# A change to a kernel

A Trainium2 kernel in raw Bass. Each change is traced through the code before it is run; then its result is given, and at the end why.

## The inputs

From the reference program:

~~~python
D_MODEL = 1024
BATCH = 1
SEQ = 256
DEPTH = 1
HG_HEADS = 4
HG_HEAD_K = 128
HG_HEAD_V = 128
HG_KEY = HG_HEADS * HG_HEAD_K
HG_VAL = HG_HEADS * HG_HEAD_V
GLA_HEADS = 4
GLA_HEAD_K = 64
GLA_HEAD_V = 128
GLA_KEY = GLA_HEADS * GLA_HEAD_K
GLA_VAL = GLA_HEADS * GLA_HEAD_V
GLA_GATE_RANK = 16
GLA_GATE_NORMALIZER = 16.0
MIX_WIDTH = HG_VAL + GLA_VAL
IN_SPLITS = (HG_KEY, HG_KEY, HG_VAL, HG_VAL, GLA_KEY, GLA_KEY, GLA_VAL, GLA_GATE_RANK, GLA_VAL)
IN_WIDTH = sum(IN_SPLITS)
CHUNK = 64
PEER_HEADS = 8
PEER_N_KEYS = 128
PEER_N_EXPERTS = PEER_N_KEYS * PEER_N_KEYS
PEER_QUERY_DIM = 256
PEER_HALF = PEER_QUERY_DIM // 2
PEER_TOPK = 16
PEER_BLOCK = 128
EPS = 1e-6
N_BRANCH = 4
BRANCH_W = D_MODEL // 2
DN_HEADS = 4
DN_DK = BRANCH_W // DN_HEADS
DN_DV = BRANCH_W // DN_HEADS
DN_CHUNK = 64
CONV_W = 4
GM_GROUPS = 4
GM_CH = BRANCH_W // GM_GROUPS
GM_CHUNK = 128
SW_HEADS = 8
SW_KV_HEADS = 2
SW_HD = BRANCH_W // SW_HEADS
SW_WINDOW = 128
SW_BLOCK = 128
MEM_LEN = 256
def setup_inputs(seed=0):
    out = dict(first_inputs(seed))
    for name, value in second_inputs(seed + 1).items():
        if name != "x":
            out[name + "_2"] = value
    return out
def setup_inputs(seed=0):
    import zlib
    import numpy as np
    out = dict(_drawn_inputs(seed))
    spreads = {}
    factors = {'hg_lower_logits': 4.292,
     'hg_norm_g': 3.03,
     'gla_norm_g': 2.877,
     'norm_mem_2': 6.334,
     'sinks_2': 120.897,
     'dn_norm_2': 4.532,
     'gm_norm_2': 8.0,
     'spatial_b_2': 5.462,
     'norm2_g': 2.878}
    for name, (base, spread) in spreads.items():
        noise = np.random.default_rng([zlib.crc32(name.encode()), seed]).standard_normal(out[name].shape)
        drawn = base * np.exp(spread * noise) if base else spread * noise
        out[name] = __import__('jax').numpy.asarray(drawn.astype(out[name].dtype))
    for name, factor in factors.items():
        out[name] = (out[name] * factor).astype(out[name].dtype)
    return out
~~~

## The kernel

This version passes the check below. Parts that the changes do not touch are left out, as marked.

~~~python
import concourse.bass as bass
from concourse import mybir
from contextlib import ExitStack
F32 = mybir.dt.float32
F32R = mybir.dt.float32r
U32 = mybir.dt.uint32
I32 = mybir.dt.int32
U8 = mybir.dt.uint8
ALU = mybir.AluOpType
ACT = mybir.ActivationFunctionType
AX = mybir.AxisListType
P = 128
D = 1024
T = 256
NT = T // P
KC = D // P
HALF = KC // 2
EPS = 1e-6
TILE = 512
RING = 3
# ... lines 21 to 29 left out
NKEY = 128
# ... lines 31 to 34 left out
GRP = 2 * GT
# ... lines 36 to 50 left out
SH, SHD = 8, 64
XH = 4
HEAD = 128
NBR = 4
MASKED = -1.0e30
# ... lines 56 to 61 stand in the diff
PIECES1 += [f"{name}{s}" for name in ("hi", "gv", "hgate", "ggate", "wo0", "wo1") for s in range(2)]
NP1 = len(PIECES1)
PIECES = PIECES1 + [f"{name}{s}" for name in ("dnq", "dnk", "dnv", "dnz", "gmu", "gmv", "gmz", "swq") for s in range(2)] + ["swkv"]
PIECES += [f"{name}{s}" for name in ("swz", "xmq", "xmz") for s in range(2)]
PIECES += [f"gate{_n}{_h}{_s}" for _n in range(2) for _h in range(2) for _s in range(2)]
for _n in range(NBR):
    PIECES += [f"gate{2 + _n // 2}{_n % 2}{_s}" for _s in range(2)] + [f"up{_n}{_s}" for _s in range(2)]
# ... lines 69 to 80 left out
def build(nc, t, out):
    ctx = ExitStack()
    with ctx:
        def sb(name, shape, dt=F32):
            return ctx.enter_context(nc.sbuf_tensor(name, shape, dt))
        def sem(name):
            return ctx.enter_context(nc.semaphore(name))
# ... lines 88 to 90 left out
        resid = sb("resid", [P, NT, D])
        ident = sb("ident", [P, P])
# ... lines 93 to 98 left out
        mhalf = sb("mhalf", [P, 16])
# ... lines 100 to 102 left out
        big, ring, actT = lease(("big", [P, NKEY * T], F32), ("ring", [P, RING, KC * TILE], F32), ("actT", [P, KC, T], F32))
        yh, _, yl, _, raw, hi, lo, x2 = lease(
# ... lines 105 to 108 left out
        ps = ctx.enter_context(nc.psum_tensor("ps", [P, 8, TILE], F32))
        C_N1, C_N2, C_PRE, C_MEM, C_LOG, C_BG, C_CONV, C_SB = 0, 8, 16, 24, 32, 40, 42, 90
        def arena(base, width):
            at = [0]
# ... lines 113 to 126 left out
        take_small = arena(small[:], 512)
# ... lines 128 to 157 left out
        gate1 = take1(NT, D)
# ... lines 159 to 185 left out
        dve_step = sem("dve_step")
        act_step = sem("act_step")
        sumsq_done = sem("sumsq_done")
        rstd_done = sem("rstd_done")
        scaled_done = sem("scaled_done")
        transposed = sem("transposed")
        actT_done = [sem("actT_by_act"), sem("actT_by_dve")]
# ... lines 193 to 257 left out
        loaded_pieces = [name for name in pieces if name[:2] != "up"]
        load_no = {name: k for k, name in enumerate(loaded_pieces)}
# ... lines 260 to 266 left out
        def piece_loads(name):
            k, s = load_no[name], raw_slot(name)
# ... lines 269 to 275 stand in the diff
            return v.rearrange("p (c n) -> p c n", c=4) if name[:2] == "up" else v
        up_order = [(k % 2, k // 2) for k in range(4)]
# ... lines 278 to 284 left out
        group_no = {g: i for i, g in enumerate(groups1)}
# ... lines 286 to 331 left out
        take2 = arena(big[:], NKEY * T)
        u1 = take2(3108)
        u2 = take2(2048)
        u3 = take2(3072)
        u4 = take2(3072)
        u5 = take2(2048)
# ... lines 338 to 351 stand in the diff
        gm_gain, dn_gain = rows[:, 0:TILE], rows[:, TILE:TILE + P]
        a_log, dt_bias, sinks = rows[:, 640:644], rows[:, 644:648], rows[:, 648:656]
# ... lines 354 to 357 left out
        norm_f = u2[:, 0:D]
# ... lines 359 to 378 left out
        take3 = arena(big[:, 0:17000], 17000)
        take3(NBR * 4 * T)
# ... lines 381 to 391 stand in the diff
        dz = take_small(NT, DH)
        dsp = take_small(NT, DH)
# ... lines 394 to 406 left out
        xmax, xnm, xden, xrec = (take_small(NT, XH) for _ in range(4))
        rows_loaded = sem("rows_loaded")
        up_loaded = sem("up_loaded")
        hg_done = sem("hg_done")
        ba_split = sem("ba_split")
        g2_done = sem("g2_done")
# ... lines 413 to 460 left out
        y_done = [sem(f"y_done{n}") for n in range(NBR)]
# ... lines 462 to 466 left out
        s_masked = sem("sw_masked")
        s_exp = sem("sw_exp")
        s_tr = sem("sw_transposed")
        s_trout = sem("sw_probT")
        so_mm = sem("sw_out")
        xs_mm = sem("xm_scores")
# ... lines 473 to 475 left out
        xs_trout = sem("xm_probT")
        xo_mm = sem("xm_out")
        yT_mm = sem("yT_mm")
        yT_hi = sem("yT_hi")
        yT_done = sem("yT_done")
        up_mm = sem("up_mm")
# ... lines 482 to 488 stand in the diff
                   "gmz0", "gmz1", "swq0", "swq1", "swkv", "swz0", "swz1", "xmq0", "xmq1", "xmz0", "xmz1"]
# ... lines 490 to 496 stand in the diff
        def piece_used(name):
            if name[:2] == "up":
                n, half = int(name[2]), int(name[3])
                return up_mm, 4 * n + max(k for k, (_, h) in enumerate(up_order) if h == half) + 1
            done, number = (group_done, group_no) if piece_no[name] < NP1 else (g2_done, g2_no)
# ... lines 502 to 514 left out
        def _(sp):
            sp.dma_start(resid[:], t["x"].rearrange("b (n p) d -> p (b n) d", p=P)).then_inc(x_then_norm_f_loaded, 16)
# ... lines 517 to 528 left out
            for k, (name, make) in enumerate(tiles1):
# ... lines 530 to 537 left out
                if name == "wq0":
                    sp.wait_ge(transposed, 8)
                    sp.wait_ge(sumsq_done, 6)
# ... lines 541 to 585 left out
            for k in range(NP1 + 2, len(loaded_pieces)):
# ... lines 587 to 589 left out
                    sp.wait_ge(qk_mm, 1)
                    sp.dma_start(mkv, t["mkv_keep"]).then_inc(mkv_moved, 16)
# ... lines 592 to 607 stand in the diff
            def link(ins):
                steps[0] += 1
                ins.then_inc(pool_step, 1)
                pool.wait_ge(pool_step, steps[0])
            def rsqrt(o, m, s, width, n):
                link(pool.tensor_scalar(m, s, 1.0 / width, EPS, ALU.mult, ALU.add))
                return pool.tensor_tensor(o, m, n, ALU.pow)
            pool.memset(ident[:], 0.0).then_inc(pool_step, 1)
            pool.memset(ones, 1.0).then_inc(pool_step, 1)
            pool.memset(mhalf[:], -0.5).then_inc(pool_step, 1)
# ... lines 618 to 626 left out
            for n in range(NT):
                pool.wait_ge(sumsq_done, 1 + n)
                rsqrt(rstd[:, n:n + 1], mean[:, n:n + 1], sumsq[:, n:n + 1], D, mhalf[:, 0:1]).then_inc(rstd_done, 1)
            for l in range(LEVELS):
# ... lines 631 to 639 left out
                pool.tensor_tensor(d[:, :, 0, :], mid, c[:, :, 0, :], ALU.subtract).then_inc(lvl_exponent, 1)
            pool.wait_ge(lvl_scaled, LEVELS - 1)
            last = cum[:, :, P - 1:P].broadcast_to([P, NF, P])
            pool.tensor_tensor(dec[:, 1, :, 0:P], last, cum[:, :, 0:P], ALU.subtract).then_inc(lvl_exponent, 1)
            for n in range(NT):
                pool.wait_ge(osum_done, n + 1)
                rsqrt(rstd_o[:, n], mean_o[:, n], sumsq_o[:, n], P, mhalf[:, 0:HEADS1]).then_inc(orstd_done, 1)
            for n in range(NT):
                pool.wait_ge(sumsq_done, 3 + n)
                rsqrt(rstd_h[:, n:n + 1], mean_h[:, n:n + 1], sumsq_h[:, n:n + 1], D, mhalf[:, 0:1]).then_inc(rstd_done, 1)
            pool.wait_ge(sumsq_done, 6)
            rsqrt(rstd_m, mean_m, sumsq_m, D, mhalf[:, 0:NT]).then_inc(rstd_done, 1)
            pool.wait_ge(x_split, 1)
            pool.tensor_tensor(xl, actT[:], xround, ALU.subtract).then_inc(x_split, 1)
# ... lines 654 to 666 left out
            for n in range(NT):
                f, x, half = slice(n, n + 1), slice(n, n + 1), mhalf[:, 0:1]
                pool.wait_ge(sumsq_done, 6 + 2 * n + 1)
                link(rsqrt(rstd_f[:, f], mean_f[:, f], sumsq_f[:, f], D, half))
                link(pool.tensor_tensor(mean_x[:, x], rstd_f[:, f], rstd_f[:, f], ALU.mult))
                pool.wait_ge(sumsq_done, 6 + 2 * n + 2)
                link(pool.tensor_tensor(sumsq_x[:, x], sumsq_x[:, x], mean_x[:, x], ALU.mult))
                link(rsqrt(rstd_x[:, x], mean_x[:, x], sumsq_x[:, x], D, half))
                pool.tensor_tensor(rstd_x[:, x], rstd_x[:, x], rstd_f[:, f], ALU.mult).then_inc(rstd_done, 1)
            pool.wait_ge(rin_done, 1)
            pool.tensor_tensor(rr.rearrange("p n f -> p (n f)"), rin.rearrange("p n f -> p (n f)"), mhalf[:], ALU.pow).then_inc(rr_done, 1)
            pool.wait_ge(gmv_sq, 2)
            rsqrt(rstd_v, mean_v, sumsq_v, TILE, mhalf[:, 0:NT]).then_inc(gmv_rstd, 1)
            for n in range(NT):
                pool.wait_ge(dosum_done, n + 1)
# ... lines 682 to 688 stand in the diff
            def link(ins):
                steps[0] += 1
                ins.then_inc(act_step, 1)
                act.wait_ge(act_step, steps[0])
# ... lines 693 to 697 left out
            for n in range(NT):
                act.activation(sqtmp[:, n], resid[:, n], ACT.Square, accum_out=sumsq[:, n:n + 1]).then_inc(sumsq_done, 1)
# ... lines 700 to 702 left out
            def copy_out_T(n_before, dst, gcol=None, first=4):
                for c in (2, 3, 6, 7):
                    act.wait_ge(transposed, n_before + c // 2 + 1)
# ... lines 706 to 708 left out
                    else:
                        ins = act.activation(dst[:, c], src, ACT.Copy, scale=cols[:, gcol + c:gcol + c + 1])
                    ins.then_inc(actT_done[0], 1)
            def copy_hi_T(n_before, gcol):
                for c in range(KC):
# ... lines 714 to 724 stand in the diff
                    act.wait_ge(up_loaded, 16 * int(name[2]) + 16)
                else:
# ... lines 727 to 732 left out
            def split_2nd_after(name):
                piece_split_hi(next_piece(name, 2))
# ... lines 735 to 789 left out
            for n in range(NT):
                act.wait_ge(o_done, n + 1)
                act.activation(sqtmp[:, n], ps[:, 4 + 2 * n:6 + 2 * n, :].rearrange("p b n -> p (b n)"), ACT.Square).then_inc(osq_done, 1)
# ... lines 793 to 795 left out
            for n in range(NT):
                act.wait_ge(h_done, 3 + n)
                act.activation(sqtmp[:, n], resid[:, n], ACT.Square, accum_out=sumsq_h[:, n:n + 1]).then_inc(sumsq_done, 1)
            act.wait_ge(mem_loaded, 16)
            act.wait_ge(sumsq_done, 4)
            for n in range(NT):
                act.activation(sqtmp[:, n], memtok[:, n], ACT.Square, accum_out=sumsq_m[:, n:n + 1]).then_inc(sumsq_done, 1)
            copy_out_T(8, actT, C_N2)
            for k in range(2):
                act.wait_ge(actT_done[k], 16)
# ... lines 806 to 819 left out
            act.wait_ge(rstd_done, 5)
            act.wait_ge(sumsq_done, 6)
            for n in range(NT):
                act.activation(memtok[:, n], memtok[:, n], ACT.Copy, scale=rstd_m[:, n:n + 1]).then_inc(mem_scaled, 1)
# ... lines 824 to 830 left out
            for k, c in enumerate(MEM_ORDER):
# ... lines 832 to 834 left out
                act.activation(memT[:, c], ps[:, c // 2, (c % 2) * T:(c % 2 + 1) * T], ACT.Copy, scale=cols[:, C_MEM + c:C_MEM + c + 1]).then_inc(memT_done, 1)
# ... lines 836 to 862 left out
            act.activation(minus_w, chosenT[:, 2], ACT.Copy, scale=-1.0).then_inc(pickT_done, 1)
            act.wait_ge(pickT_done, 3)
            act.wait_ge(mkv_moved, 16)
            def distances(g):
                if g >= GBUF:
                    act.wait_ge(onehot_by_act, g - GBUF + 1)
                act.activation(dist[:, g % GBUF], iota, ACT.Abs, scale=-1.0, bias=chosenT[:, 1, g * GRP:g * GRP + 1]).then_inc(dist_done, 1)
            def hot_row(g):
                act.wait_ge(dist_done, g + 1)
                tok = slice(g * GRP, g * GRP + 1)
                act.activation(hotB[:, g % GBUF, 0], dist[:, g % GBUF], ACT.Relu, scale=minus_w[:, tok], bias=chosenT[:, 2, tok]).then_inc(onehot_by_act, 1)
# ... lines 874 to 929 left out
            for n in range(NT):
                act.wait_ge(peer_out, 2 * n + 2)
                act.activation(probT[:, 512 + n * D:512 + (n + 1) * D], resid[:, n], ACT.Square, accum_out=sumsq_f[:, n:n + 1]).then_inc(sumsq_done, 1)
                act.wait_ge(hg_done, n + 1)
                act.activation(prob[:, n * D:(n + 1) * D], scaled2[:, n], ACT.Square, accum_out=sumsq_x[:, n:n + 1]).then_inc(sumsq_done, 1)
# ... lines 935 to 938 left out
            def from2(g):
                act.wait_ge(g2_done, g2_no[g] + 1)
                return ps[:, g2_bank[g], :]
            def out2(g, dst, func, **kw):
                act.activation(dst, from2(g), func, **kw).then_inc(g2_out, 1)
# ... lines 944 to 946 left out
            for k, name in enumerate(("dnq", "dnk", "dnv")):
                for a in range(2):
                    f = 4 * k + 2 * a
                    act.activation(convin[:, f:f + 2, CONV - 1:], from2(f"{name}{a}").rearrange("p (f t) -> p f t", f=2), ACT.Copy).then_inc(g2_out, 1)
# ... lines 951 to 962 stand in the diff
            act.wait_ge(g2_done, g2_no["ba"] + 1)
            act.activation(flat(ba), ps[:, g2_bank["ba"], 0:2 * TH], ACT.Copy).then_inc(g2_out, 1)
# ... lines 965 to 968 left out
            link(act.activation(flat(dsp), flat(dsp), ACT.Exp, scale=-1.0))
            act.activation(flat(dsp), flat(dsp), ACT.Ln, bias=1.0)
            act.activation(nega, a_log, ACT.Exp).then_inc(dln_done, 1)
            split_2nd_after("gmu0")
# ... lines 973 to 983 left out
            for n in range(NT):
                act.activation(prob[:, n * TILE:(n + 1) * TILE], gv2[:, n], ACT.Square, accum_out=sumsq_v[:, n:n + 1]).then_inc(gmv_sq, 1)
# ... lines 986 to 1000 left out
            split_2nd_after("swkv")
            act.wait_ge(x0_tr, 1)
            act.activation(flat(X), ps[:, 4:6, :].rearrange("p b n -> p (b n)"), ACT.Copy).then_inc(x_done, 1)
            for l in range(1, LEVELS):
# ... lines 1005 to 1007 left out
                if l == 3:
                    for a in range(NT):
                        out2(f"swz{a}", swz[:, a], ACT.Silu)
                if l in (4, 5):
# ... lines 1012 to 1022 stand in the diff
                    if n >= 2:
                        act.wait_ge(up_out, 4 * (n - 2) + up_order.index((tau, h)) + 1)
                    out2(f"gate{n}{h}{tau}", gsb[:, n % 2, 2 * h + tau], ACT.Sigmoid)
            split_2nd_after("gate000")
# ... lines 1027 to 1029 left out
            split_2nd_after("gate001")
            for n in range(NT):
                act.wait_ge(do_mm, n + 1)
                act.activation(prob[:, n * TILE:(n + 1) * TILE], ps[:, 4 + n, :], ACT.Square).then_inc(dosq_done, 1)
# ... lines 1034 to 1042 left out
            def sw_exp(n):
                act.wait_ge(s_masked, n + 1)
                for h in range(SH):
                    act.activation(sw_rows[n][0][:, h], sw_rows[n][0][:, h], ACT.Exp, bias=snm[:, n, h:h + 1], accum_out=sden[:, n, h:h + 1])
                act.activation(ssk[:, n], ssk[:, n], ACT.Exp).then_inc(s_exp, 1)
            def sw_copy_T(n):
                act.wait_ge(s_tr, n + 1)
# ... lines 1050 to 1057 stand in the diff
            split_2nd_after("gate110")
            for n in range(NT):
                pr = prob[:, n * 1024:(n + 1) * 1024].rearrange("p (h j) -> p h j", h=XH)
                act.wait_ge(xs_max, n + 1)
                for h in range(XH):
                    ins = act.activation(pr[:, h], ps[:, 4 + 2 * n + h // 2, (h % 2) * T:(h % 2 + 1) * T], ACT.Exp, scale=HEAD ** -0.5,
                                         bias=xnm[:, n, h:h + 1], accum_out=xden[:, n, h:h + 1])
                ins.then_inc(xs_exp, 1)
            out_gates(1, 1)
            split_2nd_after("gate111")
            for n in range(NT):
# ... lines 1069 to 1098 stand in the diff
            def link(ins):
                steps[0] += 1
                ins.then_inc(dve_step, 1)
                dve.wait_ge(dve_step, steps[0])
            def mark(ins):
                steps[0] += 1
                ins.then_inc(dve_step, 1)
            def wait_marked():
                dve.wait_ge(dve_step, steps[0])
            mark(dve.memset(own, 0.0))
            mark(dve.memset(qd, 0.0))
# ... lines 1110 to 1113 left out
            dve.tensor_tensor(lbe, logit, bcast(lbm, 1, 2), ALU.subtract).then_inc(lb_in_then_sum, 1)
            for n in range(NT):
                dve.wait_ge(rstd_done, 1 + n)
                dve.tensor_scalar(scaled[:, n], resid[:, n], rstd[:, n:n + 1], None, ALU.mult).then_inc(scaled_done, 1)
            dve.wait_ge(params_loaded, 64)
            def copy_out_T(n_before, dst, gcol=None, first=4):
                for c in (0, 1, 4, 5):
                    dve.wait_ge(transposed, n_before + c // 2 + 1)
# ... lines 1122 to 1126 left out
                    ins.then_inc(actT_done[1], 1)
            def copy_lo_T(rounded_before, gcol):
                for c in range(KC):
                    dve.wait_ge(actT_done[0], rounded_before + 2 * (c // 2) + 2)
                    src = ps[:, 4 + c // 2, (c % 2) * T:(c % 2 + 1) * T]
                    dve.scalar_tensor_tensor(xl[:, c], src, cols[:, gcol + c:gcol + c + 1], xh[:, c].bitcast(F32), ALU.mult, ALU.subtract).then_inc(actT_done[1], 1)
            def copy_lo_tiles(rounded_before, *names):
                for n in range(NT):
                    for half in range(2):
                        dve.wait_ge(actT_done[0], rounded_before + 2 * n + half + 1)
                        cut = (slice(None), slice(4 * half, 4 * half + 4), slice(n * P, (n + 1) * P))
                        dve.tensor_tensor(xl[cut], ps[:, 4 + 2 * n + half, :].rearrange("p (c t) -> p c t", c=4), xh[cut].bitcast(F32), ALU.subtract).then_inc(actT_done[1], 1)
                    if n == 0:
                        piece_split_lo(*names)
            def piece_split_lo(*names):
                for name in names:
                    dve.wait_ge(piece_hi, piece_no[name] + 1)
                    dve.tensor_tensor(part_of(lo2, name), raw_piece(name), part_of(hi2, name).bitcast(F32), ALU.subtract).then_inc(piece_lo, 1)
# ... lines 1145 to 1155 left out
            dve.tensor_copy(masks[:, LEVELS], ident[:]).then_inc(masks_done, 1)
# ... lines 1157 to 1167 left out
            dve.tensor_scalar(kF[:, 0:4], gF[:, 0:4], -1.0, 1.0, ALU.mult, ALU.add).then_inc(fgate_done, 1)
# ... lines 1169 to 1174 left out
            for f in range(NF):
                for n in range(NT):
                    tok = slice(n * P, n * P + P)
                    dve.tensor_tensor_scan(cum[:, f, tok], ones, gF[:, f, tok], 0.0, ALU.mult, ALU.add).then_inc(cum_done, 1)
# ... lines 1179 to 1207 left out
            for n in range(NT):
                dve.wait_ge(osq_done, n + 1)
                dve.tensor_reduce(sumsq_o[:, n], sqtmp[:, n].rearrange("p (h v) -> p h v", h=HEADS1), AX.X, ALU.add).then_inc(osum_done, 1)
            wait_marked()
            for n in range(NT):
                dve.wait_ge(orstd_done, n + 1)
                for h in range(HEADS1):
                    dve.scalar_tensor_tensor(mixed[:, n, h * P:(h + 1) * P], ps[:, 4 + 2 * n + h // 4, (h % 4) * P:(h % 4 + 1) * P],
                                             rstd_o[:, n, h:h + 1], gate1[:, n, h * P:(h + 1) * P], ALU.mult, ALU.mult).then_inc(mixed_done, 1)
            copy_lo_tiles(8)
            piece_split_lo("wo10", "wo11")
            for k in range(4):
# ... lines 1220 to 1222 left out
                dve.tensor_tensor(part, part, ps[:, k, :], ALU.add).then_inc(h_done, 1)
            for n in range(NT):
                dve.wait_ge(rstd_done, 3 + n)
                dve.tensor_scalar(scaled_p[:, n], resid[:, n], rstd_h[:, n:n + 1], None, ALU.mult).then_inc(scaled_done, 1)
# ... lines 1227 to 1232 left out
            for r in range(ROUNDS):
# ... lines 1234 to 1279 left out
                if r == ROUNDS - 1:
                    top1 = einv
                    link(dve.tensor_copy(top1, best[:, :, :, 0]))
                    dve.tensor_tensor(best, best, bcast(top1, 3, TOP), ALU.subtract).then_inc(soft_in, 1)
# ... lines 1284 to 1312 left out
            def onehots(g):
# ... lines 1314 to 1317 left out
                for k in range(1, GRP):
                    at = slice(g * GRP + k, g * GRP + k + 1)
# ... lines 1320 to 1340 left out
            def lo_ahead(j):
                dve.wait_ge(hi_done[V], j + 1)
                dve.tensor_tensor(lo[:, V, j % 2], raw[:, U, j % 2], hi[:, V, j % 2].bitcast(F32), ALU.subtract).then_inc(lo_done[V], 1)
# ... lines 1344 to 1350 left out
            def key_lo_ahead(j):
                key_hi, key_lo = key_out(j)
                dve.wait_ge(wh_done, j + 1)
                dve.tensor_tensor(key_lo, act_j, key_hi.bitcast(F32), ALU.subtract).then_inc(wl_done, 1)
# ... lines 1355 to 1375 left out
            for n in range(NT):
                for half in range(2):
                    part = resid[:, n, half * TILE:(half + 1) * TILE]
                    dve.tensor_tensor(part, part, ps[:, 4 + 2 * n + half, :], ALU.add).then_inc(peer_out, 1)
                dve.wait_ge(peer_out, 2 * n + 2)
                dve.wait_ge(x_then_norm_f_loaded, 32)
                dve.tensor_tensor(scaled2[:, n], resid[:, n], norm_f, ALU.mult).then_inc(hg_done, 1)
            dve.wait_ge(hg_done, NT)
            for n in range(NT):
                dve.wait_ge(rstd_done, 6 + n)
# ... lines 1386 to 1391 left out
            dve.tensor_tensor(ba_lo, ba_w, ba_hi.bitcast(F32), ALU.subtract).then_inc(ba_split, 1)
# ... lines 1393 to 1415 left out
            dve.tensor_tensor(dz, ba[:, :, DH:2 * DH], bcast(dt_bias, 1, NT), ALU.add).then_inc(dz_done, 1)
# ... lines 1417 to 1421 left out
            dve.tensor_scalar(rin.rearrange("p n f -> p (n f)"), ps[:, 4, 0:2 * TH], EPS, None, ALU.add).then_inc(rin_done, 1)
# ... lines 1423 to 1435 left out
            dve.tensor_tensor(ekd, gcs[:, 1, 0:DH], gcs[:, 0, 0:DH], ALU.subtract).then_inc(gcs_done, 1)
# ... lines 1437 to 1469 left out
            dve.tensor_tensor(Z, bcast(ident[:], 1, TH), BT, ALU.subtract).then_inc(z0_done, 1)
# ... lines 1471 to 1487 left out
            for l in range(1, LEVELS):
# ... lines 1489 to 1491 left out
                for n in range(NT):
                    part = slice(DH * n, DH * n + DH)
                    dve.wait_ge(pz_mm, NT * (l - 1) + n + 1)
                    if l < LEVELS - 1:
                        dve.tensor_tensor(X[:, part], X[:, part], ps[:, 6 + n, :].rearrange("p (h c) -> p h c", h=DH), ALU.subtract).then_inc(x_done, 1)
                    dve.tensor_tensor(Z[:, part], Z[:, part], ps[:, 4 + n, :].rearrange("p (h c) -> p h c", h=DH), ALU.subtract).then_inc(z_done, 1)
# ... lines 1498 to 1510 left out
            for n in range(NT):
# ... lines 1512 to 1516 left out
                dve.tensor_tensor(gu[:, n], gu[:, n], gz[:, n], ALU.mult).then_inc(y_done[1], 1)
# ... lines 1518 to 1522 left out
            dve.tensor_tensor(vnew, du[:, DH:TH], ps[:, 6, :].rearrange("p (h c) -> p h c", h=DH), ALU.subtract).then_inc(vnew_done, 1)
            piece_split_lo("gate011")
            for n in range(NT):
                dve.wait_ge(dosq_done, n + 1)
                dve.tensor_reduce(sumsq_a[:, n], prob[:, n * TILE:(n + 1) * TILE].rearrange("p (h v) -> p h v", h=DH), AX.X, ALU.add).then_inc(dosum_done, 1)
            wait_marked()
            for n in range(NT):
# ... lines 1530 to 1533 left out
                ins.then_inc(y_done[0], 1)
            piece_split_lo("gate100")
            off = 0
            for n in range(NT):
# ... lines 1538 to 1540 left out
                banks, per = SW_BANKS[n], SH // len(SW_BANKS[n])
                add = window[:, 1] if n == 0 else window.rearrange("p a j -> p (a j)")
# ... lines 1543 to 1550 left out
                dve.tensor_scalar(snm[:, n], smax[:, n], -1.0, None, ALU.mult).then_inc(s_masked, 1)
                piece_split_lo("gate101" if n == 0 else "gate110")
            for n in range(NT):
                dve.wait_ge(s_exp, n + 1)
                link(dve.tensor_tensor(sden[:, n], sden[:, n], ssk[:, n], ALU.add))
                link(dve.reciprocal(srec[:, n], sden[:, n]))
                if n == 0:
                    piece_split_lo("gate111")
                dve.wait_ge(so_mm, n + 1)
                for h in range(SH):
                    part = swz[:, n, h * SHD:(h + 1) * SHD]
                    ins = dve.scalar_tensor_tensor(part, ps[:, 6 + n, h * SHD:(h + 1) * SHD], srec[:, n, h:h + 1], part, ALU.mult, ALU.mult)
                ins.then_inc(y_done[2], 1)
            for n in range(NT):
# ... lines 1565 to 1592 stand in the diff
                    part_sum = merged[:, tau, half * TILE:(half + 1) * TILE]
                    g = gsb[:, n % 2, 2 * half + tau]
                    if n == 0:
                        dve.tensor_tensor(part_sum, g, ps[:, 4 + k, :], ALU.mult).then_inc(up_out, 1)
                    else:
                        link(dve.tensor_tensor(g, g, ps[:, 4 + k, :], ALU.mult))
                        dve.wait_ge(up_out, 4 * (n - 1) + up_order.index((tau, half)) + 1)
# ... lines 1600 to 1614 stand in the diff
                for _ in range(count):
                    pe.matmul(ps[:, bank, 0:P], ident[:], ident[:], start=True, stop=True)
            def transpose_by_tile(src, tile_ready, idle=(0, 0, 0)):
                for n in range(NT):
                    keep_busy(3, idle[n])
                    tile_ready(n)
                    for c in range(KC):
                        ins = pe.transpose(ps[:, 4 + c // 2, (c % 2) * T + n * P:(c % 2) * T + (n + 1) * P], src[:, n, c * P:(c + 1) * P], ident[:])
                        if n == NT - 1 and c % 2:
                            ins.then_inc(transposed, 1)
                keep_busy(3, idle[NT])
# ... lines 1626 to 1665 left out
            def bank_for(g):
                if g in g2_no:
                    return bank_for2(g)
                bank_free(g)
                return ps[:, gbank(g), :]
# ... lines 1671 to 1675 left out
            def three_products(o, cases, fresh=None, chunks=KC):
                for c in range(chunks):
                    if fresh is not None:
                        pe.wait_ge(actT_done[1], fresh + c + 1)
# ... lines 1680 to 1707 left out
            def token_piece(name, banks, signal, tile_ready=lambda n: None):
                s = int(name[-1])
                for n in range(NT):
                    tile_ready(n)
                    ins = half_sum(banks[n], name, n)
                    if s:
                        ins.then_inc(signal, 1)
                if s == 0:
                    ins.then_inc(half_mm, 1)
            def token_pieces(name):
                banks = [bank_for(f"{name}{n}") for n in range(NT)]
                for s in range(2):
                    token_piece(f"{name}{s}", banks, signal_of(f"{name}0"))
# ... lines 1721 to 1744 left out
            for l in range(LEVELS):
                if l < 4:
                    name = LEVEL_PIECES1[l]
                    if name[-1] == "0":
                        banks = [bank_for(f"{name[:-1]}{n}") for n in range(NT)]
# ... lines 1750 to 1769 left out
            for half in range(2):
                for piece in range(2):
                    token_piece(f"wo{half}{piece}", [ps[:, 2 * half + n, :] for n in range(NT)], wout_done,
                                lambda n: pe.wait_ge(actT_done[1], 8 + 2 * n + 2))
            pe.wait_ge(actT_done[1], 16 - 4)
# ... lines 1775 to 1786 left out
            for k in range(2):
                pe.wait_ge(actT_done[k], 16)
# ... lines 1789 to 1905 left out
            ins.then_inc(g2_done, 1)
# ... lines 1907 to 1909 left out
            for n in range(NT):
                for f in range(2 * DH):
                    at = n * 2 * DH + f
# ... lines 1913 to 1955 left out
            ins.then_inc(g2_done, 1)
# ... lines 1957 to 1965 left out
            for l in range(1, LEVELS):
# ... lines 1967 to 1994 left out
                else:
                    if piece[-1] == "0":
                        banks = [bank_for(f"{piece[:-1]}{n}") for n in range(NT)]
# ... lines 1998 to 2006 left out
            def early_gate(name):
                tile, half = name[:-1], int(name[-1])
                banks = [bank_for(f"{tile}{n}") if half == 0 else ps[:, g2_bank[f"{tile}{n}"], :] for n in range(NT)]
# ... lines 2010 to 2039 left out
            pe.wait_ge(y_done[0], NT)
            pe.wait_ge(y_done[1], NT)
            for n in range(NT):
                banks, per = SW_BANKS[n], SH // len(SW_BANKS[n])
# ... lines 2044 to 2050 left out
            def sw_transpose(n):
# ... lines 2052 to 2054 left out
                pe.wait_ge(s_masked, n + 1)
                for h in range(SH):
                    for b in range(n + 1):
                        at = (h * (n + 1) + b) * P
                        ins = pe.transpose(ps[:, (2 if n else 4) + at // TILE, at % TILE:at % TILE + P], pr[:, h, b * P:(b + 1) * P], ident[:])
                ins.then_inc(s_tr, 1)
            def sw_out(n):
                width = (n + 1) * P
                prT = probT[:, off[n]:off[n] + SH * width].rearrange("p (h b i) -> p h b i", h=SH, b=n + 1)
                pe.wait_ge(s_trout, n + 1)
                for h in range(SH):
                    for b in range(n + 1):
                        ins = pe.matmul(ps[:, 6 + n, h * SHD:(h + 1) * SHD], prT[:, h, b], swv[:, b, SHD * (h // 4):SHD * (h // 4) + SHD], start=(b == 0), stop=(b == n))
                ins.then_inc(so_mm, 1)
# ... lines 2069 to 2077 stand in the diff
            for n in range(NT):
                if n:
                    pe.wait_ge(y_done[2], NT)
                for h in range(XH):
# ... lines 2082 to 2087 stand in the diff
                for h in range(XH):
                    for b in range(2):
# ... lines 2090 to 2096 stand in the diff
                for h in range(XH):
# ... lines 2098 to 2121 stand in the diff
                        pe.wait_ge(up_out, 4 * (n - 1) + k + 1)
                    w_hi, w_lo = ws[half]
                    tok = slice(tau * P, (tau + 1) * P)
                    three_products(ps[:, 4 + k, :], lambda c: ((yh[:, 4 * n + c, tok], w_hi[:, c]), (yh[:, 4 * n + c, tok], w_lo[:, c]),
                                                               (yl[:, 4 * n + c, tok], w_hi[:, c])), chunks=4).then_inc(up_mm, 1)
# ... lines 2127 to 2137 stand in the diff
                        elif n:
                            ins.then_inc(half_mm, 1)
# ... lines 2140 to 2202 left out
~~~

## The check

Each version is built for the chip and then run in the instruction-level simulator with its race detector on. The run must end, and the outputs must be finite and agree with the reference within bounds. A version can fail by a data race, a semaphore race, a deadlock, NaN or inf, wrong values, a read of memory that it has not written, or a refusal by the build. The simulator fills memory that was never written with NaN and refuses most reads of bytes that still belong to an earlier tile. The race detector takes semaphore waits and drains, with what follows from them, as order. Queue order serves between TensorE's matmuls and transposes, except in the row-tile case below; on another engine it does not order a compute instruction's write after an earlier compute instruction's read, whatever the distance. It also counts as data races, when nothing orders them, two engines on one PSUM bank and 32-partition quadrant, reads included; two matmuls from different row tiles of one tiling mode into one bank and quadrant; and two Pool instructions in which different Q7 cores both read or both write the same 16 partitions, the cores being counted from each operand's start partition. A wait on an engine's compute instruction covers its earlier compute instructions. Most reads of SBUF or PSUM bytes last written under another tensor's name are refused, padding included.

## Change 1, to the kernel above

~~~diff
--- before.py
+++ after.py
@@ -56,6 +56,7 @@
 LEVEL_PIECES1 = ("hgate0", "hgate1", "ggate0", "ggate1")
 LEVEL_PIECES = ("swz0", "swz1", "xmq0", "xmq1", "xmz0", "xmz1")
 UP_AFTER = ("gate201", "gate211", "gate301", "gate311")
+UP_PLACE = (1, 0, 2, 3)
 SW_BANKS = ((4, 5), (2, 3, 6, 7))
 FEATURES = ("hq", "hf", "gqk", "dnq", "dnk", "dnv", "swq", "xmq")
 PIECES1 = [f"{name}{s}" for name in ("hq", "hf", "gqk") for s in range(2)] + ["glow"]
@@ -269,7 +270,7 @@
             return 16 * (k // 2 + 1 if k < NP1 else loads1[s] + (k - NP1) // 2 + 1)
         def raw_piece(name):
             if name[:2] == "up":
-                return up_w[:, int(name[2]), :, int(name[3]) * TILE:(int(name[3]) + 1) * TILE]
+                return up_w[int(name[2])][:, :, int(name[3]) * TILE:(int(name[3]) + 1) * TILE]
             return raw2[:, raw_slot(name)]
         def part_of(v, name):
             v = v[:, piece_slot(name)]
@@ -338,14 +339,14 @@
         u6 = take2(3072 + 512)
         zdn = take2(NT, TILE)
         gu = take2(NT, TILE)
+        swz = take2(NT, TILE)
+        xmqT = take2(4, T)
         gv2 = take2(NT, TILE)
         gz = take2(NT, TILE)
         swqT = take2(4, T)
         swkv = take2(TILE)
-        swz = take2(NT, TILE)
         prob = take2(3072)
         probT = take2(3072)
-        xmqT = take2(4, T)
         xmz = take2(NT, TILE)
         rows = take2(656)
         window = take2(2, P)
@@ -381,11 +382,12 @@
         gsb = take3(2, 4, TILE)
         merged = take3(NT, D)
         outsb = take3(NT, D)
-        norm_post = big[:, 16 * D:17 * D]
-        up_w = big[:, 4 * 4 * D:].rearrange("p (n c d) -> p n c d", n=NBR, c=4)
+        norm_post = big[:, 20 * D:21 * D]
+        up_store = big[:, 4 * 4 * D:].rearrange("p (n c d) -> p n c d", n=NBR, c=4)
+        up_w = [up_store[:, k] for k in UP_PLACE]
         sumsq_f, mean_f, rstd_f = (take_small(NT) for _ in range(3))
         sumsq_x, mean_x, rstd_x = (take_small(NT) for _ in range(3))
-        sumsq_p, mean_p, rstd_p = (take_small(NT) for _ in range(3))
+        meansq_p, mean_p, rstd_p = take_small(2, NT), take_small(NT), take_small(NT)
         ba_w = take_small(KC, 2 * DH)
         ba = take_small(NT, 2 * DH)
         beta = take_small(NT, DH)
@@ -482,7 +484,6 @@
         up_out = sem("up_out")
         merged_done = sem("merged_done")
         fin_mm = sem("fin_mm")
-        fin_copied = sem("fin_copied")
         out_done = sem("out_done")
         stored = sem("stored")
         groups2 = ["dnq0", "dnq1", "dnk0", "dnk1", "dnv0", "dnv1", "dnz0", "dnz1", "ba", "gmu0", "gmu1", "gmv0", "gmv1",
@@ -490,7 +491,7 @@
         for n in range(NBR):
             groups2 += [f"gate{n}{h}{k}" for h in range(2) for k in range(NT)]
         g2_no = {g: i for i, g in enumerate(groups2)}
-        early = [g for g in groups2 if g[:5] in ("gate0", "gate1")]
+        early = [g for g in groups2 if g[:5] in ("gate0", "gate1") or g[:6] == "gate20"]
         four = [g for g in groups2 if g != "ba"]
         g2_bank = {g: i % 2 if g in early else i % 4 for i, g in enumerate(four)}
         g2_bank["ba"] = 5
@@ -592,16 +593,19 @@
                 if loaded_pieces[k] in UP_AFTER:
                     n = UP_AFTER.index(loaded_pieces[k])
                     if n == 0:
-                        sp.wait_ge(yT_mm, NBR)
+                        sp.wait_ge(xs_mm, NT)
+                        sp.wait_ge(so_mm, NT)
                     else:
                         sp.wait_ge(up_loaded, 16 * n)
-                    sp.dma_start(up_w[:, n], t["up"][n]).then_inc(up_loaded, 16)
+                        sp.wait_ge(yT_mm, NBR)
+                    sp.dma_start(up_w[n], t["up"][n]).then_inc(up_loaded, 16)
             sp.wait_ge(piece_lo, piece_no["up01"] + 1)
             sp.dma_start(norm_post, t["norm_post_2"][0].partition_broadcast(P)).then_inc(rows_loaded, 16)
             for n in range(NT):
-                sp.wait_ge(out_done, n + 1)
-                sp.dma_start(out[0, n * P:(n + 1) * P, :], outsb[:, n]).then_inc(stored, 16)
-            sp.wait_ge(stored, 16 * NT)
+                for h in range(2):
+                    sp.wait_ge(out_done, 2 * n + h + 1)
+                    sp.dma_start(out[0, n * P:(n + 1) * P, h * TILE:(h + 1) * TILE], outsb[:, n, h * TILE:(h + 1) * TILE]).then_inc(stored, 16)
+            sp.wait_ge(stored, 2 * 16 * NT)
         @block.gpsimd
         def _(pool):
             steps = [0]
@@ -682,7 +686,11 @@
                 rsqrt(rstd_a[:, n], mean_a[:, n], sumsq_a[:, n], HEAD, mhalf[:, 0:DH]).then_inc(dors_done, 1)
             for n in range(NT):
                 pool.wait_ge(sumsq_done, 10 + n + 1)
-                rsqrt(rstd_p[:, n:n + 1], mean_p[:, n:n + 1], sumsq_p[:, n:n + 1], D, mhalf[:, 0:1]).then_inc(rstd_done, 1)
+                link(pool.tensor_scalar(mean_p[:, n:n + 1], meansq_p[:, 0, n:n + 1], EPS, None, ALU.add))
+            for n in range(NT):
+                pool.wait_ge(sumsq_done, 10 + NT + n + 1)
+                link(pool.tensor_tensor(mean_p[:, n:n + 1], mean_p[:, n:n + 1], meansq_p[:, 1, n:n + 1], ALU.add))
+                pool.tensor_tensor(rstd_p[:, n:n + 1], mean_p[:, n:n + 1], mhalf[:, 0:1], ALU.pow).then_inc(rstd_done, 1)
         @block.scalar
         def _(act):
             steps = [0]
@@ -714,11 +722,14 @@
                     act.wait_ge(transposed, n_before + c // 2 + 1)
                     src = ps[:, 4 + c // 2, (c % 2) * T:(c % 2 + 1) * T]
                     act.activation(xh[:, c], src, ACT.Copy, scale=cols[:, gcol + c:gcol + c + 1]).then_inc(actT_done[0], 1)
-            def copy_hi_tiles(n_before):
+            def copy_hi_tiles(n_before, *names):
                 for n in range(NT):
                     for half in range(2):
                         act.wait_ge(transposed, n_before + 2 * n + half + 1)
                         act.activation(xh[:, 4 * half:4 * half + 4, n * P:(n + 1) * P], ps[:, 4 + 2 * n + half, :].rearrange("p (c t) -> p c t", c=4), ACT.Copy).then_inc(actT_done[0], 1)
+                    if n == 0:
+                        for name in names:
+                            split_2nd_after(name)
             def piece_split_hi(name):
                 k = piece_no[name]
                 if name[:2] == "up":
@@ -951,12 +962,15 @@
                     split_2nd_after(f"{name}{a}")
             act.wait_ge(ba_split, 3)
             act.activation(baT, ps[0:2 * DH, 7, 0:T], ACT.Copy).then_inc(ba_split, 1)
-            for k in range(3):
+            def conv_silu(k):
                 act.wait_ge(conv_done, k + 1)
                 act.activation(flat(convT[:, 4 * k:4 * k + 4]), flat(convT[:, 4 * k:4 * k + 4]), ACT.Silu).then_inc(dnsilu_done, 1)
+            conv_silu(0)
+            conv_silu(1)
             act.wait_ge(dnsilu_done, 2)
             act.activation(flat(sqk), flat(convT[:, 0:2 * DH]), ACT.Square).then_inc(dnsilu_done, 1)
             split_2nd_after("dnz0")
+            conv_silu(2)
             for a in range(NT):
                 out2(f"dnz{a}", zdn[:, a], ACT.Silu)
             split_2nd_after("dnz1")
@@ -1012,11 +1026,11 @@
                     out2(f"xmq{l - 4}", flat(xmqT[:, 2 * (l - 4):2 * (l - 4) + 2]), ACT.Copy)
                 if l >= 2:
                     split_2nd_after(LEVEL_PIECES[l - 2])
+            for a in range(NT):
+                out2(f"xmz{a}", xmz[:, a], ACT.Silu)
             act.wait_ge(u_out_mm, 1)
             act.activation(flat(du), ps[:, 4:6, :].rearrange("p b n -> p (b n)"), ACT.Copy).then_inc(du_done, 1)
             act.activation(flat(wT), ps[:, 6, :], ACT.Copy).then_inc(du_done, 1)
-            for a in range(NT):
-                out2(f"xmz{a}", xmz[:, a], ACT.Silu)
             split_2nd_after("xmz1")
             def out_gates(n, h):
                 for tau in range(NT):
@@ -1050,8 +1064,8 @@
                 act.activation(sw_rows[n][1], ps[:, (2 if n else 4):6, :].rearrange("p b n -> p (b n)"), ACT.Copy).then_inc(s_trout, 1)
             sw_exp(0)
             split_2nd_after("gate100")
+            sw_copy_T(0)
             sw_exp(1)
-            sw_copy_T(0)
             out_gates(1, 0)
             split_2nd_after("gate101")
             sw_copy_T(1)
@@ -1069,30 +1083,33 @@
                 prT = probT[:, n * 1024:(n + 1) * 1024]
                 act.wait_ge(xs_tr, n + 1)
                 act.activation(prT, ps[:, 4 + 2 * n:6 + 2 * n, :].rearrange("p b n -> p (b n)"), ACT.Copy).then_inc(xs_trout, 1)
-            for n in range(NBR):
+            def y_hi(n):
                 act.wait_ge(yT_mm, n + 1)
                 b = 4 + 2 * (n % 2)
                 act.activation(yh[:, 4 * n:4 * n + 4].rearrange("p c t -> p (c t)"), ps[:, b:b + 2, :].rearrange("p b n -> p (b n)"), ACT.Copy).then_inc(yT_hi, 1)
+            y_hi(0)
+            y_hi(1)
             for j in range(NBR):
                 n, h = 2 + j // 2, j % 2
                 split_2nd_after(f"gate{n}{h}0")
+                if j == 0:
+                    y_hi(2)
                 split_2nd_after(f"gate{n}{h}1")
+                if j == 0:
+                    y_hi(3)
                 if j == NBR - 1:
                     out_gates(n, h)
                 split_2nd_after(f"up{j}0")
-                split_2nd_after(f"up{j}1")
                 if j < NBR - 1:
+                    split_2nd_after(f"up{j}1")
                     out_gates(n, h)
-            copy_hi_tiles(16)
+            copy_hi_tiles(16, "up31")
             for name in ("out00", "out01"):
                 split_2nd_after(name)
             for h in range(2):
                 for n in range(NT):
                     act.wait_ge(fin_mm, 2 * h + n + 1)
-                    act.activation(outsb[:, n, h * TILE:(h + 1) * TILE], ps[:, 2 * h + n, :], ACT.Copy).then_inc(fin_copied, 1)
-            for n in range(NT):
-                act.wait_ge(fin_copied, NT + n + 1)
-                act.activation(gsb[:, n, 0:2].rearrange("p a d -> p (a d)"), outsb[:, n], ACT.Square, accum_out=sumsq_p[:, n:n + 1]).then_inc(sumsq_done, 1)
+                    act.activation(gsb[:, n, h], ps[:, 2 * h + n, :], ACT.Square, scale=D ** -0.5, accum_out=meansq_p[:, h, n:n + 1]).then_inc(sumsq_done, 1)
         @block.vector
         def _(dve):
             steps = [0]
@@ -1565,28 +1582,36 @@
                 dve.wait_ge(xs_mm, n + 1)
                 link(dve.tensor_reduce(xmax[:, n], ps[:, 4 + 2 * n:6 + 2 * n, :].rearrange("p b (h j) -> p (b h) j", h=2), AX.X, ALU.max))
                 dve.tensor_scalar(xnm[:, n], xmax[:, n], -(HEAD ** -0.5), None, ALU.mult).then_inc(xs_max, 1)
+            def y_lo(n):
+                dve.wait_ge(yT_hi, n + 1)
+                b = 4 + 2 * (n % 2)
+                dve.tensor_tensor(yl[:, 4 * n:4 * n + 4].rearrange("p c t -> p (c t)"), ps[:, b:b + 2, :].rearrange("p b n -> p (b n)"),
+                                  yh[:, 4 * n:4 * n + 4].rearrange("p c t -> p (c t)").bitcast(F32), ALU.subtract).then_inc(yT_done, 1)
             piece_split_lo("gate200")
             for n in range(NT):
                 dve.wait_ge(xs_exp, n + 1)
-                link(dve.reciprocal(xrec[:, n], xden[:, n]))
+                mark(dve.reciprocal(xrec[:, n], xden[:, n]))
+            piece_split_lo("gate201")
+            y_lo(0)
+            y_lo(1)
+            piece_split_lo("up00")
+            wait_marked()
+            for n in range(NT):
                 dve.wait_ge(xo_mm, n + 1)
                 for h in range(XH):
                     part = xmz[:, n, h * HEAD:(h + 1) * HEAD]
                     ins = dve.scalar_tensor_tensor(part, ps[:, 2 + n, h * HEAD:(h + 1) * HEAD], xrec[:, n, h:h + 1], part, ALU.mult, ALU.mult)
                 ins.then_inc(y_done[3], 1)
+            y_lo(2)
+            piece_split_lo("up01")
+            y_lo(3)
             for n in range(NBR):
-                if n == 2:
-                    piece_split_lo("gate201")
-                dve.wait_ge(yT_hi, n + 1)
-                b = 4 + 2 * (n % 2)
-                dve.tensor_tensor(yl[:, 4 * n:4 * n + 4].rearrange("p c t -> p (c t)"), ps[:, b:b + 2, :].rearrange("p b n -> p (b n)"),
-                                  yh[:, 4 * n:4 * n + 4].rearrange("p c t -> p (c t)").bitcast(F32), ALU.subtract).then_inc(yT_done, 1)
-            for n in range(NBR):
-                piece_split_lo(f"up{n}0", f"up{n}1")
+                if n:
+                    piece_split_lo(f"up{n}0", f"up{n}1")
                 for k, (tau, half) in enumerate(up_order):
                     if k == 2 and n < NBR - 1:
                         piece_split_lo(next_piece(f"up{n}0", 2))
-                    if k == 3 and n == NBR - 1:
+                    if k == 2 and n == NBR - 1:
                         piece_split_lo("out00")
                     dve.wait_ge(up_mm, 4 * n + k + 1)
                     dve.wait_ge(g2_out, g2_no[f"gate{n}{half}{tau}"] + 1)
@@ -1600,15 +1625,20 @@
                         dve.tensor_tensor(part_sum, part_sum, g, ALU.add).then_inc(merged_done if n == NBR - 1 else up_out, 1)
                 if n < NBR - 1:
                     piece_split_lo(next_piece(f"up{n}1", 2))
-            copy_lo_tiles(24, "out01")
-            piece_split_lo("out10", "out11")
+            copy_lo_tiles(24)
+            piece_split_lo("out01", "out10", "out11")
             dve.wait_ge(rows_loaded, 64)
-            for n in range(NT):
-                dve.wait_ge(fin_copied, NT + n + 1)
-                mark(dve.tensor_tensor(merged[:, n], outsb[:, n], norm_post, ALU.mult))
-                dve.wait_ge(rstd_done, 8 + n)
-                wait_marked()
-                dve.scalar_tensor_tensor(outsb[:, n], merged[:, n], rstd_p[:, n:n + 1], resid[:, n], ALU.mult, ALU.add).then_inc(out_done, 1)
+            def half_row(v, n, h):
+                return v[:, n, h * TILE:(h + 1) * TILE]
+            for h in range(2):
+                for n in range(NT):
+                    dve.wait_ge(fin_mm, 2 * h + n + 1)
+                    mark(dve.tensor_tensor(half_row(merged, n, h), ps[:, 2 * h + n, :], norm_post[:, h * TILE:(h + 1) * TILE], ALU.mult))
+                    if h:
+                        wait_marked()
+                        dve.wait_ge(rstd_done, 8 + n)
+                        for k in range(2):
+                            dve.scalar_tensor_tensor(half_row(outsb, n, k), half_row(merged, n, k), rstd_p[:, n:n + 1], half_row(resid, n, k), ALU.mult, ALU.add).then_inc(out_done, 1)
         @block.tensor
         def _(pe):
             def keep_busy(bank, count):
@@ -2069,9 +2099,8 @@
             early_gate("gate100")
             sw_transpose(0)
             early_gate("gate101")
-            pe.wait_ge(s_trout, 1)
+            sw_out(0)
             sw_transpose(1)
-            sw_out(0)
             early_gate("gate110")
             sw_out(1)
             pe.wait_ge(mkv_moved, 32)
@@ -2082,6 +2111,14 @@
                     ins = pe.matmul(ps[:, 4 + 2 * n + h // 2, (h % 2) * T:(h % 2 + 1) * T], xmqT[:, h, n * P:(n + 1) * P], mkT[:, h], start=True, stop=True)
                 ins.then_inc(xs_mm, 1)
             early_gate("gate111")
+            def transpose_branch(n):
+                y, b = (zdn, gu, swz, xmz)[n], 4 + 2 * (n % 2)
+                pe.wait_ge(y_done[n], NT)
+                for c in range(4):
+                    for k in range(NT):
+                        at = c * T + k * P
+                        ins = pe.transpose(ps[:, b + at // TILE, at % TILE:at % TILE + P], y[:, k, c * P:(c + 1) * P], ident[:])
+                ins.then_inc(yT_mm, 1)
             for n in range(NT):
                 pr = prob[:, n * 1024:(n + 1) * 1024].rearrange("p (h j) -> p h j", h=XH)
                 pe.wait_ge(xs_exp, n + 1)
@@ -2090,7 +2127,11 @@
                         at = (2 * h + b) * P
                         ins = pe.transpose(ps[:, 4 + 2 * n + at // TILE, at % TILE:at % TILE + P], pr[:, h, b * P:(b + 1) * P], ident[:])
                 ins.then_inc(xs_tr, 1)
-            keep_busy(2, 6)
+            banks = [bank_for(f"gate20{n}") for n in range(NT)]
+            token_piece("gate200", banks, g2_done)
+            for n in range(2):
+                pe.wait_ge(xs_trout, n + 1)
+                transpose_branch(n)
             for n in range(NT):
                 prT = probT[:, n * 1024:(n + 1) * 1024].rearrange("p (h b i) -> p h b i", h=XH, b=2)
                 pe.wait_ge(xs_trout, n + 1)
@@ -2098,24 +2139,18 @@
                     for b in range(2):
                         ins = pe.matmul(ps[:, 2 + n, h * HEAD:(h + 1) * HEAD], prT[:, h, b], mv[:, b, h * HEAD:(h + 1) * HEAD], start=(b == 0), stop=(b == 1))
                 ins.then_inc(xo_mm, 1)
-            for n, y in enumerate((zdn, gu, swz, xmz)):
-                b = 4 + 2 * (n % 2)
-                if n >= 2:
-                    pe.wait_ge(yT_done, n - 1)
-                keep_busy(0, (0, 0, 6, 4)[n])
-                pe.wait_ge(y_done[n], NT)
-                for c in range(4):
-                    for k in range(NT):
-                        at = c * T + k * P
-                        ins = pe.transpose(ps[:, b + at // TILE, at % TILE:at % TILE + P], y[:, k, c * P:(c + 1) * P], ident[:])
-                ins.then_inc(yT_mm, 1)
+            pe.wait_ge(yT_done, 1)
+            transpose_branch(2)
+            token_piece("gate201", banks, g2_done)
+            pe.wait_ge(yT_done, 2)
+            transpose_branch(3)
             for n in range(NBR):
-                token_pieces(f"gate{2 + n // 2}{n % 2}")
-                pe.wait_ge(yT_done, NBR)
-                if n == 0:
-                    keep_busy(4, 6)
+                if n:
+                    token_pieces(f"gate{2 + n // 2}{n % 2}")
                 ws = {}
                 for k, (tau, half) in enumerate(up_order):
+                    if n == 0 and k % 2 == 0:
+                        pe.wait_ge(yT_done, 3 + k // 2)
                     if half not in ws:
                         ws[half] = need_split(f"up{n}{half}", 4)
                     if n:
@@ -2127,11 +2162,10 @@
             pe.wait_ge(g2_out, len(groups2))
             transpose_to_tiles(merged, lambda n: pe.wait_ge(merged_done, n + 3), (0, 5))
             for half in range(2):
-                keep_busy(2 + half, 6 * half)
-                for n in range(NT):
-                    if half == 0:
-                        pe.wait_ge(actT_done[1], 24 + 2 * n + 2)
-                    for s in range(2):
+                for s in range(2):
+                    for n in range(NT):
+                        if half == 0 and s == 0:
+                            pe.wait_ge(actT_done[1], 24 + 2 * n + 2)
                         ins = half_sum(ps[:, 2 * half + n, :], f"out{half}{s}", n)
                         if s:
                             ins.then_inc(fin_mm, 1)
~~~

### Trace

1. Hunks in order.
- `UP_PLACE = (1, 0, 2, 3)` and `up_w` as a list: branch 0's weights take store slot 1, branch 1's take slot 0.
- `take2` order: `swz` and `xmqT` move ahead of `gv2`. `norm_post` moves to 20D.
- `meansq_p` `[2, NT]` replaces `sumsq_p`; `fin_copied` goes.
- `early` gains `gate20*`, so their banks are i % 2.
- SP: up 0 waits `xs_mm`, `so_mm`; the others wait `yT_mm`. Stores go by half rows.
- Pool: the last rstd is built from two halves.
- ACT: the `copy_hi_tiles`, `conv_silu`, `xmz`, `sw_copy_T(0)`, `y_hi`, up-split and final Square places change.
- DVE: `y_lo` is interleaved, and the final product reads `ps[:, 2 * h + n]`.
- PE: `sw_out(0)` precedes `sw_transpose(1)`; `transpose_branch`, early `gate200`/`gate201`, and the s loop outside n in the out product.

2. Arena offsets. u1..u6 sum to 16932. Then `zdn` 16932-17956, `gu` to 18980, `swz` to 20004, `xmqT` to 21028, `gv2` to 22052, `gz` to 23076, `swqT` to 24100, `swkv` to 24612, `prob` to 27684, `probT` to 30756, `xmz` to 31780. `rows` and `window` are unmoved and end at 32692 of 32768.

3. Does up 0 land on live data? Slot 1 is 20480-24576: the tail of `xmqT`, then `gv2`, `gz`, `swqT` and most of `swkv`. `prob` starts at 24612, just clear. `xs_mm >= 2` covers the `xmqT` reads and `so_mm >= 2` the sliding-window products. PE had passed `y_done[0]` and `y_done[1]` before them, which covers `gz`. Where `mkT` and `mv` live is not printed. Slot 0 (16384-20480) holds `zdn`, `gu`, `swz`; its load waits `yT_mm >= 4`, after their transposes. The first printed checks hold.

4. `norm_post` at 20480-21504 lies in `up_w[0]`. Its load waits `piece_lo` through `up01`, and lo follows hi, so the raw reads are over.

5. Banks of `gate20*`. The list without `ba` has 23 names before `gate000`, so `gate200` is index 31, bank 1, and `gate201` is 32, bank 0. `xo_mm` writes banks 2 and 3, and branches write 4-7, so there is no overlap. `bank_for2` is left out; how it finds the previous user is undecided.

6. Conv order. The increments of `dnsilu_done` are now silu0, silu1, Square, silu2. The local wait for 2 suits Square. Consumers of values 3 and 4 are left out, so nothing is claimed.

7. Sliding-window section. `SW_BANKS = ((4, 5), (2, 3, 6, 7))`, so scores of n=1 sit in banks 2, 3, 6, 7 until DVE masks them and raises `s_masked` to 2. `sw_out(0)` writes `ps[:, 6 + n, ...]`, bank 6. Before the change PE ran `sw_transpose(1)` first, with `pe.wait_ge(s_masked, n + 1)` = 2. ACT also ran `sw_exp(1)`, which waits `s_masked` 2, ahead of `sw_copy_T(0)`. Both orders are removed together.

8. Does another line order it now? PE: `sw_transpose(0)` waits `s_masked` 1; `early_gate("gate101")` needs the lo split of gate101, which DVE does after n=0's mask and before n=1's. `sw_out(0)` waits `s_trout` 1. ACT raises that after `sw_exp(0)` (`s_masked` 1), the hi split of gate110, and `s_tr` 1. No printed wait in that chain reaches `s_masked` 2. DVE's n=1 reads of bank 6 are thus unordered with PE's writes to bank 6. Lines 2052-2054 and the body of `early_gate` are left out and could hold a wait, but no printed line does. The Trainium skill's PSUM page calls TensorE writing a bank and quadrant while VectorE reads it a collision. A late DVE read would also find the wrong scores.

9. Branch transposes. `transpose_branch(0)` writes banks 4, 5 after `xs_trout` 1; branch 1 writes 6, 7 after 2. Branch 2 waits `yT_done` 1, branch 3 waits 2. ACT reads first, and DVE `y_lo` waits `yT_hi`. Up n=0 writes bank 4 after `yT_done` 3 and bank 6 after 4, matching branches 2 and 3.

10. Circular wait around branch 3? DVE needs `xo_mm` 2 for `y_done[3]`. Before it, DVE needs the hi of `up00`, which needs `gate200` used; PE issued that before branches 0 and 1. `up01` lo needs ACT's hi, which needs `gate201`, issued by PE before it waits `yT_done` 2. DVE reaches `y_lo(1)` before `up00`. No cycle.

11. Piece order on DVE: gate200, gate201, up00, up01, gate210, gate211, up10, and so on to out00, out01, out10, out11. It agrees with `piece_no`. ACT hi runs in the same order, with out01 after the first tile of `copy_hi_tiles`.

12. Final reduction. `scale=D ** -0.5` is 1/32, so the two sums are halves of the mean square; EPS is added once. `sumsq_done` reaches 11, 12, 13, 14, as Pool waits, and each dependent Pool step is linked. Scratch `gsb[:, n, h]` is free, since `merged_done` 4 precedes `fin_mm`. Stores wait `out_done` 1..4, and DVE makes them in that order: n=0 halves, then n=1.

13. Final PSUM reads. ACT waits `fin_mm, 2 * h + n + 1`, then Squares `ps[:, 2 * h + n, :]`. DVE waits the same `fin_mm` value and multiplies the same bank by `norm_post`. Trip h=0, n=0: both wait 1 and read bank 0. Last trip h=1, n=1: both wait 4 and read bank 3.

14. Is there an order between them? DVE's previous work, lo of out11, waits ACT's hi of out11, which stands before ACT's first Square, so it does not cover the Square. At h=1, n=0, DVE waits `rstd_done` 8 only after its own bank 2 read. Before its bank 3 read that wait covers ACT's bank 2 Square (`sumsq_done` 13), not the bank 3 one. ACT never waits for DVE here. The removed `fin_copied` had kept DVE on `outsb` in SBUF. The PSUM page counts a ScalarE read with a VectorE read of one bank and quadrant as a collision, and the check counts reads too. Every line of this pair is printed, so this race is certain.

15. Ranking. Both findings are unordered accesses to a PSUM bank. The bank 6 overwrite (step 8) comes earlier, with a small hidden part; the ACT and DVE reads of banks 0-3 (step 14) are fully visible. No deadlock or build refusal was found ahead of them. The forecast is a data race on PSUM.

Verdict before the run: it fails with a data race (chance of passing: 3 in 100).

### Result

The version failed with a data race.

~~~text
PsumBankConflict: PSUM bank conflict (core 0): PE WRITE(ps) and the earlier DVE READ(ps) both use PSUM bank 6, partitions 0-31, and nothing orders them: the earlier instruction is DVE instruction #1568 and engine PE is only synchronized with DVE instructions through #1565.
Prior Instruction I-3055 : DVE TensorScalarPtr out=[dt.float32@big_set+26660:[[32768, 128], [1, 512]]] in=[dt.float32@ps_set+3072:[[4096, 128], [1, 512]], 0.125, dt.float32@big_set+32436:[[32768, 128], [0, 2], [1, 256]]] op0=AluOpType.mult reverse0=False op1=AluOpType.add reverse1=False apply_transpose=False is_tensor_scalar_addr=False is_scalar_tensor_tensor=True is_tensor_tensor_scan=False negate_second_output=False  update:S[dve_step]++1
Current Instruction I-6803 :  PE Matmult wait:S[sw_probT]>=1 out=[dt.float32@ps_set+3072:[[4096, 128], [1, 64]]] in=[dt.float32@big_set+24356:[[32768, 128], [1, 64]], dt.float32@big_set+27684:[[32768, 128], [1, 128]]] start_tensor_calc=True stop_tensor_calc=True tile_size=(128, 128) tile_position=(0, 0) 
~~~

## Trying a fix

Step 8 names it: PE's `sw_out(0)` Matmult writes bank 6, while DVE #1568 is the n=1 mask there; `s_trout` 1 orders DVE only through #1565. PE needs `s_masked` at `NT` first. Step 14's ACT and DVE reads of banks 0-3 are ordered by `sumsq_done`.

~~~diff
--- before.py
+++ after.py
@@ -1633,5 +1633,5 @@
             for h in range(2):
                 for n in range(NT):
-                    dve.wait_ge(fin_mm, 2 * h + n + 1)
+                    dve.wait_ge(sumsq_done, 10 + 2 * h + n + 1)
                     mark(dve.tensor_tensor(half_row(merged, n, h), ps[:, 2 * h + n, :], norm_post[:, h * TILE:(h + 1) * TILE], ALU.mult))
                     if h:
@@ -2100,4 +2100,5 @@
             sw_transpose(0)
             early_gate("gate101")
+            pe.wait_ge(s_masked, NT)
             sw_out(0)
             sw_transpose(1)
~~~

`s_masked` 2 covers every DVE read of the n=1 scores, and DVE raises it before its first wait for `so_mm`, so no cycle appears. `sumsq_done` 11 to 14 puts each DVE read after ACT's Square of the same bank and, through it, after `fin_mm`; ACT waits for nothing in that DVE loop. The main risk is another hidden fault around the moved weights, `bank_for2` or the place of `mkT` and `mv`, which left-out lines decide. Chance of passing: 82 in 100.

The patched version passed the check.

The pass confirms that the two waits together satisfy the check; the patched version was not run on a chip. The second hunk was never tested alone. The patch cures the fault. It gives up `sw_out(0)` overlapping the n=1 masking, and ACT and DVE reading one final bank together. The cause says "`s_trout` 1 orders DVE only through #1565"; the message gives that limit for PE as a whole, not for that one wait.

## Why change 1 failed

The deciding rule is the check's: two engines on one PSUM bank and 32-partition quadrant need an order, reads included. The Trainium skill's PSUM page makes such overlap a hardware collision, with error 1004 and wrong read data, so a run on a chip can end with that error or wrong data whenever the accesses overlap (not run). Before the change, the `s_masked` 2 waits in `sw_transpose(1)` and `sw_exp(1)` protected bank 6, and `fin_copied` kept DVE off banks 0-3.

The trace in hindsight. Steps 7 and 8 decided it: both removed orders, and a chain that never reaches `s_masked` 2. Step 8 left the body of `early_gate` and the omitted `sw_transpose` lines open; the message settles that they hold no covering wait. The offsets of step 2 agree with the message: `probT` at 27684, `window` at 32436.

The reads of banks 0-3 in step 14 were not reached in the failing run, so no message confirms them. In the patched version DVE waits `sumsq_done` there. Step 5's doubt about `bank_for2` and step 6's about the left-out consumers of `dnsilu_done` led to no failure in the patched version.

To carry over. When a matmul or copy is moved ahead of another on its queue, list the waits that the passed-over instructions made, on every engine in its chain, and check that one still covers the last reader of the PSUM bank it writes. When a reader moves from an SBUF copy to the PSUM bank itself, check its order against the other engine reading that bank.
